# A change to a kernel

A Trainium2 kernel in raw Bass. Each change is traced through the code before it is run; then its result is given, and at the end why.

## The inputs

From the reference program:

~~~python
D_MODEL = 2048
BATCH = 1
SEQ = 256
DEPTH = 1
EPS = 1e-6
HEAD_DIM = 128
GLA_HEADS = 4
GLA_DK = 64
GLA_DV = 128
GLA_GATE_RANK = 16
GLA_TAU = 16.0
GLA_CHUNK = 64
DIL_HEADS = 12
DIL_PATTERNS = ((128, 1), (512, 4), (2048, 16))
ROPE_THETA = 500000.0
ROPE_DIM = HEAD_DIM // 4
MASK_VALUE = -1e30
PEER_HEADS = 8
PEER_NKEYS = 128
PEER_NEXPERTS = PEER_NKEYS * PEER_NKEYS
PEER_QDIM = 256
PEER_TOPK = 16
PEER_TOKEN_BLOCK = 128
GLA_QK_W = GLA_HEADS * GLA_DK
GLA_V_W = GLA_HEADS * GLA_DV
DIL_W = DIL_HEADS * HEAD_DIM
MIX_W = GLA_V_W + DIL_W
IN_SPLITS = (GLA_QK_W, GLA_QK_W, GLA_V_W, GLA_GATE_RANK, GLA_GATE_RANK, GLA_V_W, DIL_W, DIL_W, DIL_W)
IN_W = sum(IN_SPLITS)
DEPTH_2 = 2
EXPAND = 2
D_INNER = EXPAND * D_MODEL
PLE_DIM = 256
N_MIXERS = 2
POOL_WINDOWS = (2, 4, 8, 16)
N_POOL_GROUPS = len(POOL_WINDOWS)
POOL_GROUP_DIM = D_INNER // N_POOL_GROUPS
LRU_HEADS = 16
LRU_BLOCK = D_INNER // LRU_HEADS
CONV_WIDTH = 4
LRU_C = 8.0
RMS_EPS = 1e-6
def setup_inputs(seed=0):
    out = dict(first_inputs(seed))
    for name, value in second_inputs(seed + 1).items():
        if name != "x":
            out[name + "_2"] = value
    return out
def setup_inputs(seed=0):
    import zlib
    import numpy as np
    out = dict(_drawn_inputs(seed))
    spreads = {}
    factors = {'gla_bias_f': 3.072,
     'gla_bias_b': 2.828,
     'gla_out_g': 10.739,
     'q_norm_g': 6.163,
     'k_norm_g': 5.665,
     'conv_b_2': 3.192,
     'lru_ba_2': 61.381,
     'lru_bx_2': 36.427,
     'g_ple_in_2': 15.799,
     'norm2_g': 9.599,
     'g_post_2': 3.086,
     'pool_b_2': 3.018,
     'pool_scale_2': 4.132,
     'g_ple_out_2': 3.058}
    for name, (base, spread) in spreads.items():
        noise = np.random.default_rng([zlib.crc32(name.encode()), seed]).standard_normal(out[name].shape)
        drawn = base * np.exp(spread * noise) if base else spread * noise
        out[name] = jnp.asarray(drawn.astype(out[name].dtype))
    for name, factor in factors.items():
        out[name] = (out[name] * factor).astype(out[name].dtype)
    return out
~~~

## The kernel

This version passes the check below. Parts that the changes do not touch are left out, as marked.

~~~python
import itertools
import concourse.bass as bass
from concourse import mybir
F32 = mybir.dt.float32
FR = mybir.dt.float32r
U32 = mybir.dt.uint32
ALU = mybir.AluOpType
ACT = mybir.ActivationFunctionType
AX = mybir.AxisListType
T = 256
D = 2048
KD = 16
NRAW = 3
NSPL = 3
PARTS = [(0, 72), (72, 56)]
NB = 4
NC = 4
NQ = T // NB
NG = 16
NEG = -3.0e38
VECS = [
    ("norm1_g", 16), ("norm2_g", 16), ("gla_bias", 4), ("gla_out_g", 4), ("q_norm_g", 1), ("k_norm_g", 1),
# ... lines 23 to 26 left out
VOFF = {}
# ... lines 28 to 31 left out
NVEC = _n
SETS = {"logexp": "natural_log_exp_and_others", "gelu": "gelu_apprx_tanh_and_others",
        "sigmoid": "sigmoid_and_others"}
C_GLA = 0
C_ATT = C_GLA + 13
C_WO = C_ATT + 36
C_Q = C_WO + 16
# ... lines 39 to 42 left out
C_L = [C_U1 + 56]
C_O = [C_L[0] + 80]
C_E = [C_O[0] + 32]
C_G = [C_E[0] + 2]
# ... lines 47 to 50 left out
NCH = C_G[1] + 16
LEAD = [4, 7]
O_END = [[C_O[l] + (LEAD[l] + i if i < LEAD[l] else 2 * i + 1) for i in range(16)] for l in range(2)]
EXTRA = {C_WO + 3: 2, C_L[0] + 1: 0, C_G[0] + 1: 0, C_G[0] + 2: 1, C_L[1] + 1: 0, C_L[1] + 3: 1, C_G[1] + 1: 0, C_G[1] + 2: 1}
C_DOWN = [C_D0, C_D1]
C_UP = [C_U0, C_U1]
class Steps:
    def __init__(self, sem, names):
        self.sem, self.names, self.k = sem, list(names), 0
        self.value = {n: i + 1 for i, n in enumerate(self.names)}
        assert len(self.value) == len(self.names)
    def one(self, name):
        assert self.names[self.k] == name, (name, self.names[self.k])
        self.k += 1
        return 1
    def at(self, name):
        return self.value[name]
def build(nc, d, out):
    place = {"at": 640}
    def put(name, shape, dt=F32):
        size = 4
        for x in shape[1:]:
            size *= x
        t = nc.alloc_sbuf_tensor_at(name, shape, dt, offset=place["at"])
        place["at"] += (size + 31) // 32 * 32
        assert place["at"] <= 229368, (name, place["at"])
        return t
    def sem(name):
        return nc.alloc_semaphore(name)
    XT = put("XT", [128, KD, T])
    def stream():
        place["at"] += (704 - place["at"]) % 1024
    stream()
    A = put("A", [128, KD, 2, T], FR)
    place["at"] += 64
    RAW = put("RAW", [128, NRAW, 2048])
    WH = put("WH", [128, NSPL, 2048], FR)
    WL = put("WL", [128, NSPL, 2048], FR)
    VEC = put("VEC", [128, NVEC])
    ONES = put("ONES", [128, 128])
    IDENT = put("IDENT", [128, 128])
    SQ = put("SQ", [128, 2, T])
    R = put("R", [128, T])
    TMP = put("TMP", [128, 2, T])
# ... lines 95 to 97 left out
    M = put("M", [128, KD, 2, T], FR)
    MB = put("MB", [128, 2, T])
    GM = put("GM", [128, 2, 128])
    RC = put("RC", [32, 2, T])
    RP = put("RP", [32, 32])
    SCM = put("SCM", [128, T])
    UPW = put("UPW", [32, 512])
    GD = put("GD", [32, T])
    gla = [place["at"]]
    GQ = put("GQ", [128, 2, T])
    GK = put("GK", [128, 2, T])
    GV = put("GV", [128, 4, T])
    GR = put("GR", [128, 4, T])
    gla.append(place["at"])
    QKV = put("QKV", [128, 3, 3, T])
    BL = put("BL", [128, 4, 4])
    DC = put("DC", [128, 4, 4])
    gla.append(place["at"])
    VN = put("VN", [128, 4, 2, 128])
    KN = put("KN", [128, 4, 2, 128])
    SS = put("SS", [128, 4, 3, 128])
# ... lines 119 to 126 left out
    WX_HIGH = put("WX_HIGH", [128, 2048], FR)
# ... lines 128 to 130 left out
    WX_LOW = put("WX_LOW", [128, 2048], FR)
# ... lines 132 to 135 left out
    ACC = put("ACC", [128, T])
    place["at"] = base
    GA = put("GA", [128, 72, T])
    I1T = put("I1T", [128, T])
    I2T = put("I2T", [128, T])
    GTT = put("GTT", [128, T])
    IOTA = put("IOTA", [128, 128])
    peer = place["at"]
    TV = put("TV", [128, 2, 16, 16])
    TI = put("TI", [128, 2, 16, 16], U32)
    TF = put("TF", [128, 16, 16])
    BV = put("BV", [128, 8, 16])
    BPI = put("BPI", [128, 128], U32)
    BPX = put("BPX", [128, 2, 128], U32)
    BPF = put("BPF", [128, 2, 128])
    CD = put("CD", [128, 16, 16])
    IX = put("IX", [128, 3, 128])
    ES = SP8[:, 0, 0:16]
    OA = put("OA", [128, 2, NB, 128])
    OB = put("OB", [128, 2, NB, 128])
    place["at"] = peer
    stream()
    CO = put("CO", [128, NC, 2, T], FR)
    place["at"] = base
    P = put("P", [128, 2, 2, T], FR)
    PT = put("PT", [128, 2, T])
    Y = put("Y", [128, 32, 2, T], FR)
    late = place["at"]
    DD = put("DD", [128, 8, 2, T], FR)
    ZS = put("ZS", [128, 4, T])
    INV = put("INV", [128, 4, 16])
    UP = put("UP", [128, 3, 16 + T])
    place["at"] = late
    UCS = put("UCS", [128, 2, 4, T])
    ZBS = put("ZBS", [128, 2, 4, T])
    RG = put("RG", [128, 4, T])
    IG = put("IG", [128, 4, T])
    place["at"] = late
    OO = put("OO", [128, 16, T])
    place["at"] = base + 4096 + 2048
    YQ = put("YQ", [128, 32, 2, T])
    WX = []
    for x in range(2):
        place["at"] = base + 4096 + 2048 + 30720 * x + 64
        both = put(f"WX{x}", [128, 2, 2048], FR)
# ... lines 181 to 183 left out
    UQ = put("UQ", [128, 2, 4 + T])
    place["at"] = base + 4096 + 2048 + 49152
    EE = put("EE", [128, 16, T])
    BANK = [nc.alloc_psum_tensor(f"PS{i}", [128, 512], F32) for i in range(8)]
    QY = GA[:, 40:56, :]
    SK = GA[:, 32:40, :].rearrange("p n t -> p (n t)").rearrange("p (c k) -> p c k", c=16)
    SC = GA[:, 56:72, :].rearrange("p n t -> p (n t)").rearrange("p (a c k) -> p a c k", a=2, c=16)
    BB, LS, E1, E2 = (XT[:, 4 * i:4 * i + 4, :] for i in range(4))
    KS = LS
    XF = XT[:, :, :].rearrange("p k t -> p (k t)")
    ST = XF.rearrange("p (s j t) -> p s j t", s=2, t=NG)
    GRING = [x.rearrange("p (s g j t) -> p s g j t", s=2, g=T // NG, t=NG)
             for x in (XF, GA[:, 56:72, :].rearrange("p n t -> p (n t)"))]
    x_away = nc.dram_tensor("x_away", (128, KD * T), F32).ap()
    gates_away = nc.dram_tensor("gates_away", (128, T // NG, 128, NG), F32).ap()
    SM = TMP[:, :, :].rearrange("p s (a c) -> p s a c", a=2)
    SB = {0: SB0, 2: GA[:, 56:72, :], 4: OO, 6: EE, 8: OO}
    def vec(name, i=0, p0=0, p1=128):
        o = VOFF[name] + i
        return VEC[p0:p1, o:o + 1]
# ... lines 204 to 213 left out
    def down_part(p):
        return [down[j] for j in range(PARTS[p][0], sum(PARTS[p]))]
    def up_part(p):
        return [up[:, j, :] for j in range(PARTS[p][0], sum(PARTS[p]))]
# ... lines 218 to 235 left out
    W_HIGH, W_LOW, W_BEFORE, last_in = [], [], [], {}
    for c in range(NCH):
        s = ("extra", EXTRA[c]) if c in EXTRA else (c - sum(x < c for x in EXTRA)) % NSPL
        W_HIGH.append(WX[EXTRA[c]][0] if c in EXTRA else WH[:, s, :])
        W_LOW.append(WX[EXTRA[c]][1] if c in EXTRA else WL[:, s, :])
# ... lines 241 to 248 left out
    s_gout = [sem("gates_away_landed0"), sem("gates_away_landed1")]
    s_gin = [sem("gates_back_landed0"), sem("gates_back_landed1")]
    s_pt = [sem(f"p_landed{l}") for l in range(2)]
    s_raw = [sem(f"raw_landed{i}") for i in range(NRAW)]
    s_out = sem("out_landed")
    s_hi = sem("chunk_high_made")
    s_lo = sem("chunk_low_made")
    s_used = sem("chunk_used")
    s_ah, s_al = sem("a_high_made"), sem("a_low_made")
    s_sq = sem("square_made")
    s_acc = sem("squares_added")
    s_sum = sem("squares_summed")
    s_r = sem("r_made")
    s_sp8 = [sem("sp8_act"), sem("sp8_dve")]
# ... lines 263 to 265 left out
    s_zsig, s_zm = sem("z_sigmoid_made"), sem("z_multiplied")
    s_gsig, s_gm = sem("gate_sigmoid_made"), sem("gate_multiplied")
    s_om, s_eg, s_em = sem("o_scaled"), sem("e_times_gain"), sem("e_scaled")
    s_ev, s_eva = sem("evacuated_dve"), sem("evacuated_act")
    bank, need, EV, EVA = {}, {}, {}, {}
    held = {}
    def plan(key, b, by, value):
        bank[key], need[key] = b, held.get(b)
        held[b] = (by, value)
    n_ev = n_eva = 0
    def up_bank(p, q):
        return 4 * (1 - p) + q if q < 4 else 4 * p + (C_UP[p] + q) % 4
    acc0, acc1 = {}, {}
    for m in range(10):
        acc0[m] = acc1[m - 1] if m else 0
        acc1[m] = acc0[m] + (15 if m % 2 else 4)
    def plan_dve(key, b):
        nonlocal n_ev
        n_ev += 1
        EV[key] = n_ev
        plan(key, b, s_ev, n_ev)
    for c in range(C_GLA, C_WO):
# ... lines 288 to 322 left out
    PIECES = {"gate": [(0, 2), (2, 4), (4, 6), (6, 8), (8, 12), (12, 16)],
              "lru": [(0, 1), (1, 2), (2, 4), (4, 8), (8, 12), (12, 16)],
              "last": [(0, 4), (4, 8), (8, 12), (12, 14), (14, 16)]}
    UPD = {("gate", 0): 0, ("lru", 0): 6, ("gate", 1): 12, ("last", 1): 18}
    ENDS = [(12, 16, (i,)) for i in range(4)]
    POOL_ENTRY = [(0, 14, (0, 1)), (14, 16, (0,)), (14, 16, (1,)), (0, 16, (2,)), (0, 8, (3,)), "sums", (8, 16, (3,)),
                  (0, 16, (4,))]
    GATE_ENTRY = [(0, 4, (0,)), (0, 4, (1,)), (4, 8, (0, 1)), (0, 8, (2,)), (8, 12, (0, 1, 2)), (0, 12, (3,))] + ENDS + [
        (0, 5, (4,)), "sums", (5, 16, (4,))]
    LRU_ENTRY = [(0, 12, (0, 1, 2, 3))] + ENDS + [(0, 2, (4,)), "sums", (2, 16, (4,))]
    def two(names):
        return [[(x, h) for h in range(w, 12, 2) for x in names] for w in range(2)]
# ... lines 335 to 337 left out
    AP = [Steps(sem(f"att_pe{w}"), ap_n[w]) for w in range(2)]
    AA = [Steps(sem(f"att_act{w}"), aa_n[w]) for w in range(2)]
    AD = [Steps(sem(f"att_dve{w}"), ad_n[w]) for w in range(2)]
    GP = Steps(sem("gla_pe"), ["up", "vt0", "vt1", "kt0", "kt1"] + [(x, k) for k in range(3) for x in ("sp", "st")]
               + [(x, h) for h in range(4) for x in ("sc0", "sc1", "o", "ss")])
    GS = Steps(sem("gla_act"), ["abs", "exp", "ln", "E1", "E2", "DC", "vn0", "vn1", "kn0", "kn1"]
               + [(x, h) for h in range(4) for x in ("er", "ot", "sq", "ln", "rs")])
    GL = Steps(sem("gla_dve"), ["z", "ls0", "ls", "scan", "bl", "rv", "bb", "ks"]
# ... lines 346 to 349 left out
    TP = Steps(sem("topk_pe"), [("sc", q, a) for q in range(4) for a in range(2)] + [("tr", a) for a in range(2)])
    TS = Steps(sem("topk_act"), [("sc", q, a) for q in range(4) for a in range(2)]
               + [x for a in range(2) for x in (("ex", a), ("ix", a, 0), ("ix", a, 1), ("ix", a, 2))])
    TD = Steps(sem("topk_dve"), [(s, a, hc) for q in range(4) for a in range(2) for hc in range(4 * q, 4 * q + 4)
# ... lines 354 to 363 left out
    SETTLE = {C_WO + 4, C_Q + 3, C_D0 + 3, gate_at[1] + 2, gate_at[16] + 1, gate_at[33] + 2, gate_at[48] + 1,
# ... lines 365 to 388 left out
    ENTRY_LEAD = (5, 6, 6, 7)
    GATE_LEAD = {i: i + 3 + (i > 12) for i in range(4, 15)}
    s_silu = sem("silu_made")
    RECUR_END = [(0,), (1,), (2, 3), (4,), (5, 6), (7, 8)]
    L1 = Steps(sem("lru_dve"), ["u0"] + [(s, g, i) for g in range(8) for j in range(5)
                                         for s, i in (("lo", j - 1), ("c2", j), ("c1", j), ("c0", j)) if 0 <= i < 4])
    LA = Steps(sem("lru_act"), [(s, g, i) for g in range(8) for j in range(5)
                                for s, i in (("c3", j), ("hi", j - 1)) if 0 <= i < 4])
    RD = Steps(sem("recur_dve"), [(x, g) for g in range(8) for x in ("ui", "v", "us", "sc", "zy", "lo")])
    RA = Steps(sem("recur_act"), [(x, g) for g in range(8) for x in ("rg", "ig", "th", "ex", "q", "mx", "sr", "hi")])
    def sp_program(e):
        x4 = d["xt"].rearrange("p (k t) -> p k t", k=KD)
        def piece(i):
            e.dma_start(XT[:, 4 * i:4 * i + 4, :], x4[:, 4 * i:4 * i + 4, :]).then_inc(s_xt[i], 16)
        p2 = d["p_2"].rearrange("p (l k t) -> p l k t", l=2, k=2)
        piece(0)
        for c in range(NCH):
            if c >= NRAW:
                e.wait_ge(s_lo, c - NRAW + 1)
            e.dma_start(RAW[:, c % NRAW, :], order[c]).then_inc(s_raw[c % NRAW], 16)
            if c == 0:
                e.dma_start(VEC[:, :], d["vecs"][:, :]).then_inc(s_vec, 16)
# ... lines 411 to 414 left out
            if c == C_L[0] + 4:
                e.wait_ge(s_used, C_L[0])
                e.dma_start(INV[:, :, :], d["c_inv"].rearrange("p (g t) -> p g t", g=4)).then_inc(s_const["inv"], 16)
                e.dma_start(PT[:, :, :], p2[:, 0]).then_inc(s_pt[0], 16)
# ... lines 419 to 426 left out
    def block(e, ps, c, b, x, k, first, last):
        wh, wl = W_HIGH[c][:, b * 128:b * 128 + 128], W_LOW[c][:, b * 128:b * 128 + 128]
        e.matmul(ps, wh, x[:, k, 0, :], start=first, stop=False, skip_group_check=True)
        e.matmul(ps, wh, x[:, k, 1, :], start=False, stop=False, skip_group_check=True)
        return e.matmul(ps, wl, x[:, k, 0, :], start=False, stop=last, skip_group_check=True)
    def psum(key):
        return BANK[bank[key]][:, 0:T]
    def wait_bank(e, key):
        if need[key]:
            e.wait_ge(*need[key])
    def settle(e, b):
        for i in range(4):
            at = T + i % 2 * 128
            e.transpose(BANK[b][:, at:at + 128], IDENT[:, :], IDENT[:, :])
    def tile(e, c, x):
        wait_bank(e, c)
        e.wait_ge(s_lo, c + 1)
        if c in SETTLE:
            settle(e, bank[c])
        for b in range(16):
            ins = block(e, psum(c), c, b, x, b, b == 0, b == 15)
            if b == 15:
                ins.then_inc(s_used, 1)
            yield b
    def summed(e, m):
        if m == 0:
            e.wait_ge(s_const["ones"], 16)
        else:
            e.wait_ge(s_r, 2 * m - 1)
        if m == 2:
            e.wait_ge(s_ev, EV["up", 1, [up_bank(1, q) for q in range(8)].index(4)])
        e.wait_ge(s_acc, acc1[m])
        if m % 2:
            e.matmul(BANK[4][:, 0:T], ONES[:, :], ACC[:, :], start=True, stop=True).then_inc(s_sum, 1)
        else:
            for i in range(2):
                ins = e.matmul(BANK[4][:, 0:T], ONES[:, :], SB[m][:, i, :], start=(i == 0), stop=(i == 1))
            ins.then_inc(s_sum, 1)
    def entering(e, m, N, c0, steps):
        ready = -1
        for step in steps:
            if step == "sums":
                summed(e, m)
                continue
            k0, k1, tiles = step
            for k in range(k0, k1):
                for i in tiles:
                    if k == 0:
                        wait_bank(e, c0 + i)
                        e.wait_ge(s_lo, c0 + i + 1)
                    if k > ready:
                        e.wait_ge(s_al, 16 * N + k + 1)
                        ready = k
                    ins = block(e, psum(c0 + i), c0 + i, k, A, k, k == 0, k == 15)
                    if k == 15:
                        ins.then_inc(s_used, 1)
    def gla_pe(e, s):
# ... lines 484 to 525 left out
        if 12 <= s < 28:
# ... lines 527 to 557 left out
            if w == 2:
                e.wait_ge(GS.sem, GS.at(("sq", h)))
                e.matmul(BANK[3][:, 0:T], ONES[:, :], BB[:, h, :], start=True, stop=True).then_inc(
                    GP.sem, GP.one(("ss", h)))
    def att_pe(e, x, h):
        w, s = h % 2, h % 3
        if x == "p0":
# ... lines 565 to 575 left out
            e.matmul(BANK[5][:, :], ONES[:, :], A1[:, w].rearrange("p a t -> p (a t)"), start=True,
                     stop=True).then_inc(AP[w].sem, AP[w].one(("ss", h)))
        if x == "p1":
            e.wait_ge(AD[w].sem, AD[w].at(("nk", h)))
            e.wait_ge(s_const["rot"], 16)
            e.matmul(BANK[5][0:32, :], RP[:, :], QKV[0:32, s, 0:2, :].rearrange("p a t -> p (a t)"), start=True,
                     stop=True).then_inc(AP[w].sem, AP[w].one(("ro", h)))
        if x == "p2":
            e.wait_ge(AD[w].sem, AD[w].at(("r3", h)))
# ... lines 585 to 603 left out
    def pe_first(e):
        for i in range(2):
            e.wait_ge(s_lo, i + 1)
            for k in range(8):
                e.wait_ge(s_al, k + 1)
# ... lines 609 to 633 left out
    def pe_out(e):
        n = 0
        for i in range(3):
            e.wait_ge(s_lo, C_WO + i + 1)
            wait_bank(e, C_WO + i)
            if i == 0:
# ... lines 640 to 669 left out
    def pe_query(e):
        e.wait_ge(s_al, 16 + 15)
        for c in range(C_Q, C_Q + 16):
            for b in tile(e, c, A):
                if c == C_Q and b == 14:
                    summed(e, 1)
                    e.wait_ge(s_al, 32)
                if c >= C_Q + 4 and (c - C_Q) % 4 < 2 and b == 7:
                    topk_pe(e, (c - C_Q) // 4 - 1, (c - C_Q) % 4)
    def topk_pe(e, q, a):
        if q == 0 and a == 0:
            e.wait_ge(s_const["sub_keys"], 16)
        e.wait_ge(s_ev, EV[C_Q + 4 * q + 3])
        n = 2 * q + a
        if n >= 2:
            e.wait_ge(TS.sem, n - 1)
        for c in range(4):
            hc = 4 * q + c
            ins = e.matmul(BANK[5 + n % 2][:, c * 128:c * 128 + 128], QY[:, hc, a * 128:a * 128 + 128], SK[:, hc, :],
                           start=True, stop=True, skip_group_check=True)
        ins.then_inc(TP.sem, TP.one(("sc", q, a)))
    def topk_index_pe(e, a):
        e.wait_ge(TD.sem, TD.at(("g2", a)))
        e.wait_ge(TS.sem, TS.at(("ix", 0, 2) if a else ("sc", 3, 1)))
        for c in range(3):
            ins = e.transpose(BANK[7][:, c * 128:c * 128 + 128], IX[:, c, :], IDENT[:, :])
        ins.then_inc(TP.sem, TP.one(("tr", a)))
    def gates_pe(e, q):
        e.wait_ge(s_row, q + 1)
        e.wait_ge(s_col, q + 1)
        if q >= 2:
            e.wait_ge(s_gev, q - 1)
        for k in range(NB):
            ins = e.matmul(BANK[5 + q % 2][:, k * 128:k * 128 + 128], OA[:, q % 2, k, :], OB[:, q % 2, k, :],
                           start=True, stop=True, skip_group_check=True)
        ins.then_inc(s_gate, 1)
    def down_pe(e, p):
        for jj in range(PARTS[p][1]):
            c = C_DOWN[p] + jj
            qs = [q for q in range(NQ) if p == 0 and gate_at[q] == c]
            for b in tile(e, c, A):
                if p == 0 and jj < 2 and b == 7:
                    topk_pe(e, 3, jj)
                for a in range(2):
                    if p == 0 and c == topk_end[a] + 1 and b == 4:
                        topk_index_pe(e, a)
                if qs and b in (8, 14) and b // 14 < len(qs):
                    gates_pe(e, qs[b // 14])
    def up_pe(e, p):
        n = PARTS[p][1]
        for jj in range(n):
            c = C_UP[p] + jj
            e.wait_ge(s_lo, c + 1)
            e.wait_ge(s_cl, n_coef[p, jj])
            for dt in range(16):
# ... lines 725 to 733 left out
    def pe_peer(e):
        down_pe(e, 0)
        up_pe(e, 0)
        down_pe(e, 1)
        up_pe(e, 1)
    def pe_pool(e):
        c0 = C_L[0]
        entering(e, 2, 2, c0, POOL_ENTRY)
        for g in range(4):
            for x in range(20):
                c = c0 + 20 * g + x
                if x in (12, 13, 18, 19):
                    e.wait_ge(L0.sem, L0.at(("lo", g, 7)))
                    e.wait_ge(s_lo, c + 1)
                    for o in range(2):
                        wait_bank(e, (c, o))
# ... lines 750 to 755 left out
    def wait_y(e, l, k):
        if l == 0:
            e.wait_ge(L0.sem, L0.at(("ly", k // 8, k % 8)))
        else:
            e.wait_ge(RD.sem, RD.at(("lo", k // 4)))
    def pe_oproj(e, l):
        c0, n = C_O[l], LEAD[l]
        for hf in range(2):
            for i in range(n):
                c = c0 + n * hf + i
                if hf == 0:
                    wait_bank(e, ("o", l, i))
                    if l and i == 4:
                        e.wait_ge(RA.sem, RA.at(("ig", 7)))
                e.wait_ge(s_lo, c + 1)
                if hf == 0 and i == 1:
                    settle(e, bank["o", l, i])
# ... lines 773 to 777 left out
        for i in range(n, 16):
            wait_bank(e, ("o", l, i))
            for hf in range(2):
                c = c0 + 2 * i + hf
                e.wait_ge(s_lo, c + 1)
                for b in range(16):
                    ins = block(e, psum(("o", l, i)), c, b, Y, 16 * hf + b, hf == b == 0, hf == 1 and b == 15)
                ins.then_inc(s_used, 1)
    def pe_ple(e, l):
        for x in range(2):
            c = C_E[l] + x
            e.wait_ge(s_lo, c + 1)
            if x == 0:
                e.wait_ge(s_pl, l + 1)
# ... lines 792 to 800 left out
    def pe_gate(e, l):
        c0, m = C_G[l], 5 + 4 * l
        entering(e, m - 1, 3 + 2 * l, c0, GATE_ENTRY)
        for c in range(c0 + 5, c0 + 16):
            for _ in tile(e, c, A):
                pass
        summed(e, m)
    def pe_lru(e):
        c0 = C_L[1]
        entering(e, 6, 4, c0, LRU_ENTRY)
        for g in range(8):
            for x in range(9):
                c = c0 + 9 * g + x
                if x == 8:
                    e.wait_ge(s_lo, c + 1)
                    if g == 0:
                        e.wait_ge(s_r, 14)
# ... lines 818 to 848 left out
    def hi(e, c):
        e.wait_ge(s_raw[c % NRAW], 16 * (c // NRAW + 1))
        if W_BEFORE[c] is not None:
            e.wait_ge(s_used, W_BEFORE[c] + 1)
        if c == C_WO + 3:
            e.wait_ge(GL.sem, GL.at(("lo", 3)))
        if c == C_L[0] + 1:
            e.wait_ge(s_cl, n_coef[1, 23])
        for l in range(2):
            if c in (C_G[l] + 1, C_G[l] + 2):
                e.wait_ge(s_used, C_E[l])
        e.activation(W_HIGH[c], RAW[:, c % NRAW, :], ACT.Copy).then_inc(s_hi, 1)
    def hi_to(e, c):
        while at_hi["n"] <= min(c, NCH - 1):
            hi(e, at_hi["n"])
            at_hi["n"] += 1
    def square(e, m, k, src):
        if m % 2:
            if k >= 2:
                e.wait_ge(s_acc, acc0[m] + max(1, k - 2))
            dst = SQ[:, k % 2, :]
        else:
            dst = SB[m][:, k, :]
        e.activation(dst, src, ACT.Square).then_inc(s_sq, 1)
    def a_high(e, N, k, gain):
        if k == 0 and N:
            e.wait_ge(s_used, a_free[N])
        e.activation(A[:, k, 0, :], XT[:, k, :], ACT.Copy, scale=gain).then_inc(s_ah, 1)
    def norm(e, m, loaded=False):
        if not loaded:
            e.preload_act_table_set(SETS["logexp"])
        e.wait_ge(s_sum, m + 1)
        if m in r_last:
            e.wait_ge(*r_last[m])
        if m == 0:
            e.wait_ge(s_vec, 16)
        e.activation(R[:, :], BANK[4][:, 0:T], ACT.Ln, bias=vec("eps"), scale=1.0 / D).then_inc(s_r, 1)
        e.wait_ge(s_r, 2 * m + 1)
        e.activation(R[:, :], R[:, :], ACT.Exp, scale=-0.5).then_inc(s_r, 1)
# ... lines 888 to 953 left out
        def put_const(name, dst, src):
            e.dma_start(dst, src).then_inc(s_const[name], 16)
        def constants():
            put_const("ones", ONES[:, :], d["ones"][:, :])
            put_const("gla_up", UPW[:, :], d["gla_up"][:, :])
            put_const("scan", SCM[:, :], d["c_scan"][:, :])
            put_const("ident", IDENT[:, :], d["ident"][:, :])
            put_const("gmask", GM[:, :, :], d["c_gmask"].rearrange("p (a t) -> p a t", a=2))
            put_const("rot", RP[:, :], d["c_rot"][:, :])
            put_const("rope", RC[:, :, :], d["c_rope"].rearrange("p (a t) -> p a t", a=2))
            put_const("bias", MB[:, :, :], d["c_bias"].rearrange("p (a t) -> p a t", a=2))
# ... lines 965 to 1008 left out
        norm(e, 1, loaded=True)
    def act_query(e):
        e.wait_ge(s_al, 32)
        e.dma_start(x_away, XF).then_inc(s_xout, 16)
        e.wait_ge(s_used, C_Q)
        e.dma_start(IOTA[:, :], d["c_iota"][:, :]).then_inc(s_const["iota"], 16)
        e.dma_start(SK[:, :, :], d["sub_keys"].rearrange("p (c k) -> p c k", c=16)).then_inc(s_const["sub_keys"], 16)
        for c in range(C_Q, C_Q + 16):
            hi_to(e, c + 2)
            if c >= C_Q + 4 and (c - C_Q) % 4 < 2:
                topk_scores(e, (c - C_Q) // 4 - 1, (c - C_Q) % 4)
    def topk_scores(e, q, a):
        e.wait_ge(TP.sem, TP.at(("sc", q, a)))
        e.activation(SC[:, a, 4 * q:4 * q + 4, :], BANK[5 + a][:, :].rearrange("p (c k) -> p c k", c=4),
                     ACT.Copy).then_inc(TS.sem, TS.one(("sc", q, a)))
    def gates_out(e, q):
        w, s = q % 4, q // 4 % 2
        e.wait_ge(s_gate, q + 1)
        if w == 0 and q >= 8:
            e.wait_ge(s_gout[s], 16 * (q // 8))
        if q == 0:
            e.wait_ge(s_xout, 16)
        e.activation(ST[:, s, :, w * NB:w * NB + NB].rearrange("p j t -> p t j"),
                     BANK[5 + q % 2][:, :].rearrange("p (t j) -> p t j", t=NB), ACT.Copy).then_inc(s_gev, 1)
        if w == 3:
            e.wait_ge(s_gev, q + 1)
            e.dma_start(gates_away[:, q // 4, :, :], ST[:, s, :, :]).then_inc(s_gout[s], 16)
    def gates_in(e, p, r):
        p0, n = PARTS[p]
        s, before = r % 2, p0 + 8 * (r - 1)
        if r == 0:
            for x in range(2):
                e.wait_ge(s_gout[x], 16 * (T // NG // 2))
        if r >= 2:
            e.wait_ge(s_times, before)
        e.dma_start(GRING[p][:, s], gates_away[:, :, p0 + 8 * r:p0 + 8 * r + 8, :]).then_inc(s_gin[s], 16)
    def gelu(e, p, jj):
        c = C_DOWN[p] + jj
        e.wait_ge(s_ev, EV[c])
        if p == 0 and jj == 32:
            e.wait_ge(TP.sem, TP.at(("sc", 3, 1)))
        if p == 1:
            e.wait_ge(s_cl, n_coef[0, jj])
        if p == 0 and jj == 56:
            e.wait_ge(TD.sem, TD.at(("g2", 1)))
        e.activation(GA[:, jj, :], TMP[:, n_gelu[p, jj] % 2, :], ACT.Gelu_apprx_tanh).then_inc(s_gelu, 1)
# ... lines 1055 to 1081 left out
    def coef_hi(e, p, i):
        k = n_coef[p, i]
        e.wait_ge(s_times, PARTS[p][0] + i + 1)
        if k > NC:
            e.wait_ge(s_used, coef_used[k - NC])
        e.activation(CO[:, (k - 1) % NC, 0, :], GA[:, i, :], ACT.Copy).then_inc(s_ch, 1)
    def up_act(e, p):
        n = PARTS[p][1]
        for jj in range(n):
            if p == 0 or jj < n - 1:
                hi_to(e, C_UP[p] + jj + (3 if p == 1 and jj == n - 2 else 2))
            if jj + 3 < n:
                coef_hi(e, p, jj + 3)
            if jj % 8 == 4 and 2 <= jj // 8 + 2 < n // 8:
                gates_in(e, p, jj // 8 + 2)
            if p == 0 and jj == n - 4:
                e.wait_ge(s_times, n)
                e.dma_start(XF, x_away).then_inc(s_xback, 16)
    def act_peer(e):
        down_act(e, 0)
        up_act(e, 0)
        down_act(e, 1)
        up_act(e, 1)
    def act_softplus(e):
        lam = VEC[:, VOFF["lru_L_2"]:VOFF["lru_L_2"] + 32]
        e.wait_ge(s_vec, 16)
        e.activation(SP8[:, 1, :], lam, ACT.Abs).then_inc(s_sp8[0], 1)
        e.wait_ge(s_sp8[0], 1)
        e.activation(SP8[:, 0, :], SP8[:, 1, :], ACT.Exp, scale=-1.0).then_inc(s_sp8[0], 1)
        e.wait_ge(s_sp8[1], 1)
        e.activation(SP8[:, 2, :], SP8[:, 1, :], ACT.Ln).then_inc(s_sp8[0], 1)
    def act_pool(e):
        c0 = C_L[0]
# ... lines 1115 to 1126 left out
        norm(e, 2, loaded=True)
# ... lines 1128 to 1135 left out
    def act_oproj(e, l):
        c0, m = C_O[l], 3 + 4 * l
# ... lines 1138 to 1145 left out
                    e.wait_ge(s_used, C_E[0] + 2)
                e.activation(P[:, :, 0, :], PT[:, :, :], ACT.Copy).then_inc(s_ph, 1)
        for i in range(16):
            c = O_END[l][i]
            hi_to(e, c + 2)
            e.wait_ge(s_used, c + 1)
            e.activation(OO[:, i, :], psum(("o", l, i)), ACT.Copy, scale=vec("g_post_2", 16 * l + i))
            square(e, m, i, psum(("o", l, i)))
        e.preload_act_table_set(SETS["logexp"])
        hi_to(e, C_G[l])
        norm(e, m, loaded=True)
    def e_out(e, l, x):
        e.wait_ge(s_used, C_E[l] + x + 1)
        for q in range(4):
            e.activation(EE[:, 8 * x + 2 * q:8 * x + 2 * q + 2, :],
                         BANK[bank["e", l, x, q]][:, :].rearrange("p (a t) -> p a t", a=2), ACT.Copy).then_inc(s_eva, 1)
    def a_high_piece(e, N, done, k0, k1, gain):
        e.wait_ge(s_upd, done)
        for k in range(k0, k1):
            a_high(e, N, k, vec(gain[0], gain[1] + k))
    def act_ple(e, l):
        c0, N, gain = C_G[l], 3 + 2 * l, ("g_ple_in_2", 16 * l)
        def high(x):
            a_high_piece(e, N, UPD["gate", l] + x + 1, *PIECES["gate"][x], gain)
# ... lines 1170 to 1181 left out
    def act_gate(e, l):
        c0, m = C_G[l], 5 + 4 * l
        for k in range(KD):
            square(e, m - 1, k, XT[:, k, :])
        hi_to(e, c0 + 6)
        norm(e, m - 1)
        def sig(i):
            e.wait_ge(s_ev, EV[c0 + i])
            e.activation(TMP[:, i % 2, :], TMP[:, i % 2, :], ACT.Sigmoid).then_inc(s_gsig, 1)
        def sqr(i):
            e.wait_ge(s_gm, 16 * l + i + 1)
            square(e, m, i, EE[:, i, :])
        def gain(i):
            e.wait_ge(s_sq, 16 * m + i + 1)
            e.activation(EE[:, i, :], EE[:, i, :], ACT.Copy, scale=vec("g_ple_out_2", 16 * l + i)).then_inc(s_eg, 1)
        for i in range(16):
            if 4 <= i < 15:
                hi_to(e, c0 + GATE_LEAD[i])
            sig(i)
            if i:
                sqr(i - 1)
            if 0 < i < 15:
                gain(i - 1)
            if i == 14:
                hi_to(e, c0 + 19)
        sqr(15)
        norm(e, m)
        gain(14)
        gain(15)
        if l == 0:
            for x, (k0, k1) in enumerate(PIECES["lru"]):
                if x == 3:
                    hi_to(e, c0 + 20)
                a_high_piece(e, 4, UPD["lru", 0] + x + 1, k0, k1, ("g_pre_2", 16))
    def recur_act(e, g, x):
        if x == 0:
            e.wait_ge(s_used, C_L[1] + 9 * g + 9)
            if g:
                e.wait_ge(RD.sem, RD.at(("zy", g - 1)))
# ... lines 1221 to 1253 left out
        c0 = C_L[1]
# ... lines 1255 to 1275 left out
                    e.wait_ge(L1.sem, L1.at(("c0", g, x - 2)))
# ... lines 1277 to 1280 left out
    def act_program(e):
# ... lines 1282 to 1292 left out
        act_gate(e, 1)
    at_lo = {"n": 0}
    def lo(e, c):
        e.wait_ge(s_hi, c + 1)
        e.tensor_tensor(W_LOW[c], RAW[:, c % NRAW, :], W_HIGH[c].bitcast(F32), ALU.subtract).then_inc(s_lo, 1)
    def lo_to(e, c):
        while at_lo["n"] <= min(c, NCH - 1):
            lo(e, at_lo["n"])
            at_lo["n"] += 1
    def a_low(e, N, k, gain):
        e.wait_ge(s_ah, 16 * N + k + 1)
        e.scalar_tensor_tensor(A[:, k, 1, :], XT[:, k, :], gain, A[:, k, 0, :].bitcast(F32), ALU.mult,
                               ALU.subtract).then_inc(s_al, 1)
    def fold(e, m, i):
        S, w = SB[m], 4
        if i < 3:
            e.wait_ge(s_sq, 16 * m + 4 * i + 8)
            rest = S[:, 4 * i + 4:4 * i + 8, :]
        else:
            w, rest = 2, S[:, 2:4, :]
        if i:
            e.wait_ge(s_acc, acc0[m] + i)
        e.tensor_tensor(S[:, 0:w, :], S[:, 0:w, :], rest, ALU.add).then_inc(s_acc, 1)
    def add_square(e, m, k):
        e.wait_ge(s_sq, 16 * m + k + 1)
        if k == 1:
            e.wait_ge(s_sum, m - 1)
            e.tensor_tensor(ACC[:, :], SQ[:, 0, :], SQ[:, 1, :], ALU.add).then_inc(s_acc, 1)
        elif k > 1:
            e.wait_ge(s_acc, acc0[m] + k - 1)
            e.tensor_tensor(ACC[:, :], ACC[:, :], SQ[:, k % 2, :], ALU.add).then_inc(s_acc, 1)
    def gla_dve(e, s):
        B4 = BB[:, :, :].rearrange("p n (c j) -> p n c j", c=4)
        if s == 0:
            e.wait_ge(GP.sem, GP.at("up"))
            e.wait_ge(s_sq, 16)
            for n in range(4):
                ins = e.tensor_scalar(BB[:, n, :], BANK[3 + n // 2][:, (n % 2) * T:(n % 2) * T + T],
                                      vec("gla_bias", n), None, ALU.add)
            ins.then_inc(GL.sem, GL.one("z"))
        if s == 2:
            e.wait_ge(GS.sem, GS.at("ln"))
            e.scalar_tensor_tensor(BB[:, :, :], BB[:, :, :], 0.0, E2[:, :, :], ALU.min, ALU.subtract).then_inc(
                GL.sem, GL.one("ls0"))
            e.wait_ge(GL.sem, GL.at("ls0"))
# ... lines 1338 to 1385 left out
        if 12 <= s < 28:
# ... lines 1387 to 1404 left out
            if w == 3:
# ... lines 1406 to 1413 left out
                e.wait_ge(GL.sem, GL.at(("hi", h)))
                e.tensor_tensor(M[:, h, 1, :], ot, M[:, h, 0, :].bitcast(F32), ALU.subtract).then_inc(
                    GL.sem, GL.one(("lo", h)))
    def att_dve(e, x, h):
        w, s = h % 2, h % 3
        S, qk = AD[w], QKV[:, s, 0:2, :]
# ... lines 1420 to 1434 left out
        if x == "sm":
# ... lines 1436 to 1440 left out
            e.wait_ge(S.sem, S.at(("sm", h)))
            e.tensor_reduce(A5[:, w, 0], A1[:, w], AX.X, ALU.max, negate=True).then_inc(S.sem, S.one(("mx", h)))
        if x == "rc":
            e.wait_ge(AA[w].sem, AA[w].at(("e1", h)))
# ... lines 1445 to 1449 left out
        if x == "hi":
# ... lines 1451 to 1453 left out
            e.tensor_tensor(M[:, 4 + h, 1, :], BANK[7][:, 0:T], M[:, 4 + h, 0, :].bitcast(F32),
                            ALU.subtract).then_inc(S.sem, S.one(("lo", h)))
    def scaled(e, c, dst, m, p1=128):
        e.wait_ge(s_used, c + 1)
        e.wait_ge(s_r, 2 * m + 2)
        e.tensor_tensor(dst, psum(c)[0:p1], R[0:p1, :], ALU.mult).then_inc(s_ev, 1)
    def dve_first(e):
        lo_to(e, 0)
# ... lines 1462 to 1497 left out
    def dve_out(e):
# ... lines 1499 to 1508 left out
        for n in range(16):
            c = C_WO + n
            lo_to(e, c + (4 if n < 3 else 3 if n < 14 else 2))
            e.wait_ge(s_used, c + 1)
            e.tensor_tensor(XT[:, n, :], XT[:, n, :], psum(c), ALU.add).then_inc(s_ev, 1)
            e.wait_ge(s_ev, EV[c])
            gain = vec("norm2_g", n)
            e.tensor_scalar(A[:, n, 0, :], XT[:, n, :], gain, None, ALU.mult).then_inc(s_ah, 1)
            a_low(e, 1, n, gain)
            if n > 1:
                add_square(e, 1, n - 1)
        add_square(e, 1, 15)
    def dve_query(e, topk):
        for n in range(16):
            for _ in range(topk_at.count(C_Q + n)):
                next(topk)
            lo_to(e, C_Q + n + 2)
            scaled(e, C_Q + n, QY[:, n, :], 1)
    def topk_dve(e):
        def go(ins, name):
            return ins.then_inc(TD.sem, TD.one(name))
# ... lines 1530 to 1546 left out
        for a in range(2):
            EQ = SC[:, a].rearrange("p c k -> p (c k)").rearrange("p (c k) -> p c k", k=16)
# ... lines 1549 to 1607 left out
    def row_hot(e, q):
        if q >= 2:
            e.wait_ge(s_gate, q - 1)
        if q % 32 == 0:
            e.wait_ge(TS.sem, TS.at(("ix", q // 32, 2)))
        e.tensor_tensor(OA[:, q % 2, :, :], IOTA[:, :].unsqueeze(1).broadcast_to([128, NB, 128]),
                        I1T[:, q * NB:q * NB + NB].unsqueeze(2).broadcast_to([128, NB, 128]), ALU.is_equal)
        column_hot(e, q, NB - 1).then_inc(s_row, 1)
    def column_hot(e, q, k):
        tok = q * NB + k
        return e.tensor_scalar(OB[:, q % 2, k, :], IOTA[:, :], I2T[:, tok:tok + 1], GTT[:, tok:tok + 1],
                               ALU.is_equal, ALU.mult)
# ... lines 1620 to 1640 left out
    def gate_mult(e, p, i):
        r, s = i // 8, i // 8 % 2
        if i % 8 == 0:
            e.wait_ge(s_gin[s], 16 * n_gin[p, r])
        e.wait_ge(s_gelu, n_gelu[p, i])
        G = GA[:, i, :].rearrange("p (g t) -> p g t", t=NG)
        e.tensor_tensor(G, G, GRING[p][:, s, :, i % 8, :], ALU.mult).then_inc(s_times, 1)
    def coef_lo(e, p, i):
        k = n_coef[p, i]
        e.wait_ge(s_ch, k)
        e.tensor_tensor(CO[:, (k - 1) % NC, 1, :], GA[:, i, :], CO[:, (k - 1) % NC, 0, :].bitcast(F32),
                        ALU.subtract).then_inc(s_cl, 1)
    def up_dve(e, p):
        n = PARTS[p][1]
# ... lines 1655 to 1675 left out
    def dve_peer(e, topk):
        down_dve(e, 0, topk)
        assert next(topk, "end") == "end"
        up_dve(e, 0)
        down_dve(e, 1)
        up_dve(e, 1)
    def dve_softplus(e):
        lam = VEC[:, VOFF["lru_L_2"]:VOFF["lru_L_2"] + 32]
        E_, Y_, M_ = SP8[:, 0, :], SP8[:, 1, :], SP8[:, 2, :]
# ... lines 1685 to 1687 left out
        e.wait_ge(s_sp8[0], 3)
        e.scalar_tensor_tensor(E_, Y_, -1.0, E_, ALU.add, ALU.subtract).then_inc(s, 1)
        e.wait_ge(s, 2)
        e.reciprocal(Y_, Y_).then_inc(s, 1)
        e.wait_ge(s, 3)
        e.tensor_tensor(E_, E_, Y_, ALU.mult).then_inc(s, 1)
        e.wait_ge(s, 4)
        e.tensor_tensor(M_, M_, E_, ALU.subtract).then_inc(s, 1)
        e.tensor_scalar(Y_, lam, -1.0, 0.0, ALU.mult, ALU.max).then_inc(s, 1)
        e.wait_ge(s, 6)
# ... lines 1698 to 1702 left out
        c0 = C_L[0]
# ... lines 1704 to 1723 left out
    def pool_u(e, g, i, c):
# ... lines 1725 to 1735 left out
        e.scalar_tensor_tensor(TMP[:, s, :], UP[:, src, 16:16 + T], 1.0 / w, UP[:, 0, 16:16 + T], ALU.mult,
                               ALU.subtract).then_inc(L0.sem, L0.one(("df", g, i)))
        if g == i == 0:
            e.wait_ge(s_const["inv"], 16)
# ... lines 1740 to 1742 left out
        e.wait_ge(L0.sem, L0.at(("fx", g, i)))
        e.tensor_tensor(TMP[:, s, 0:16], UP[:, src, 16:32], UP[:, 0, 16:32], ALU.subtract).then_inc(
            L0.sem, L0.one(("fy", g, i)))
        e.wait_ge(L0.sem, L0.at(("fy", g, i)))
        e.tensor_copy(DD[:, i, 0, :], TMP[:, s, :]).then_inc(L0.sem, L0.one(("hi", g, i)))
        e.wait_ge(L0.sem, L0.at(("hi", g, i)))
        e.tensor_tensor(DD[:, i, 1, :], TMP[:, s, :], DD[:, i, 0, :].bitcast(F32), ALU.subtract).then_inc(
            L0.sem, L0.one(("lo", g, i)))
    def pool_y(e, g, i0, c):
        e.wait_ge(s_used, c + 1)
        for o in range(2):
# ... lines 1754 to 1763 left out
            e.wait_ge(L0.sem, L0.at(("hy", g, i)))
            e.tensor_tensor(Y[:, n, 1, :], TMP[:, s, :], Y[:, n, 0, :].bitcast(F32), ALU.subtract).then_inc(
                L0.sem, L0.one(("ly", g, i)))
    def dve_oproj(e, l):
        c0, m = C_O[l], 3 + 4 * l
        if l == 1:
            z_mult(e, 7, 3)
        for c in range(c0, C_E[l]):
            for i in range(1, 16):
                if O_END[l][i] + 2 == c:
                    add_square(e, m, i)
            lo_to(e, c + 2)
            if l == 1 and c - c0 < len(RECUR_END):
                for x in RECUR_END[c - c0]:
                    recur_dve(e, 7, x)
            if c == c0 + 3:
                e.wait_ge(s_ph, l + 1)
                e.tensor_tensor(P[:, :, 1, :], PT[:, :, :], P[:, :, 0, :].bitcast(F32), ALU.subtract).then_inc(s_pl, 1)
        add_square(e, m, 15)
    def dve_ple(e, l):
        def times_r(x):
            k0, k1 = PIECES["gate"][x]
            e.tensor_tensor(OO[:, k0:k1, :], OO[:, k0:k1, :], R[:, :].unsqueeze(1).broadcast_to([128, k1 - k0, T]),
                            ALU.mult).then_inc(s_om, 1)
        def to_x(x):
            k0, k1 = PIECES["gate"][x]
            e.wait_ge(s_om, 6 * l + x + 1)
            e.tensor_tensor(XT[:, k0:k1, :], XT[:, k0:k1, :], OO[:, k0:k1, :], ALU.add).then_inc(s_upd, 1)
        def lows(x):
            for k in range(*PIECES["gate"][x]):
                a_low(e, 3 + 2 * l, k, vec("g_ple_in_2", 16 * l + k))
        lo_to(e, C_G[l])
        e.wait_ge(s_r, 2 * (3 + 4 * l) + 2)
        for x in range(6):
            times_r(x)
            if x in (1, 3, 5):
                lows(x - 1)
            if x == 5:
                lo_to(e, C_G[l] + 3)
            to_x(x)
            if x in (1, 3):
                lows(x)
                lo_to(e, C_G[l] + (x + 1) // 2)
        lows(5)
        lo_to(e, C_G[l] + 4)
    def dve_gate(e, l):
        c0, m = C_G[l], 5 + 4 * l
        def mul(i):
            e.wait_ge(s_gsig, 16 * l + i + 1)
            e.tensor_tensor(EE[:, i, :], EE[:, i, :], TMP[:, i % 2, :], ALU.mult).then_inc(s_gm, 1)
        for i in range(4):
            fold(e, m - 1, i)
        lo_to(e, c0 + 6)
        for i in range(16):
            if i >= 2:
                e.wait_ge(s_gm, 16 * l + i - 1)
            scaled(e, c0 + i, TMP[:, i % 2, :], m - 1)
            if i:
                mul(i - 1)
            if i >= 3:
                add_square(e, m, i - 2)
            if 4 <= i < 15:
                lo_to(e, c0 + GATE_LEAD[i])
        mul(15)
        add_square(e, m, 14)
        add_square(e, m, 15)
        if l == 0:
            lo_to(e, c0 + 19)
        e.wait_ge(s_r, 2 * m + 2)
        stage = ("last", "lru")[l == 0]
        def lows(x):
            for k in range(*PIECES["lru"][x]):
                a_low(e, 4, k, vec("g_pre_2", 16 + k))
        for x, (k0, k1) in enumerate(PIECES[stage]):
            e.wait_ge(s_eg, 16 * l + k1)
            e.tensor_tensor(EE[:, k0:k1, :], EE[:, k0:k1, :], R[:, :].unsqueeze(1).broadcast_to([128, k1 - k0, T]),
                            ALU.mult).then_inc(s_em, 1)
            if l == 0 and x:
                lows(x - 1)
            e.wait_ge(s_em, 6 * l + x + 1)
            e.tensor_tensor(XT[:, k0:k1, :], XT[:, k0:k1, :], EE[:, k0:k1, :], ALU.add).then_inc(s_upd, 1)
        if l == 0:
            lows(5)
            lo_to(e, c0 + 20)
            for i in range(4):
                fold(e, 6, i)
            lo_to(e, c0 + 22)
    def recur_dve(e, g, x):
        S, UC, ZB = RD, UCS[:, g % 2], ZBS[:, g % 2]
# ... lines 1853 to 1873 left out
        if x == 8:
            e.wait_ge(RA.sem, RA.at(("hi", g)))
            e.tensor_tensor(Y[:, 4 * g:4 * g + 4, 1, :], ZB, Y[:, 4 * g:4 * g + 4, 0, :].bitcast(F32),
                            ALU.subtract).then_inc(S.sem, S.one(("lo", g)))
    def lru_conv(e, g, i):
        n = 4 * g + i
        UC, U = UCS[:, g % 2, i, :], UQ[:, n % 2, :]
        for k in (2, 1, 0):
            if k == 2:
                e.wait_ge(LA.sem, LA.at(("c3", g, i)))
            else:
                e.wait_ge(L1.sem, L1.at((f"c{k + 1}", g, i)))
            e.scalar_tensor_tensor(UC, U[:, 1 + k:1 + k + T], vec("conv_w_2", 32 * k + n), UC, ALU.mult,
                                   ALU.add).then_inc(L1.sem, L1.one((f"c{k}", g, i)))
    def lru_low(e, g, i):
        n = 4 * g + i
        e.wait_ge(LA.sem, LA.at(("hi", g, i)))
        e.tensor_tensor(Y[:, n, 1, :], UCS[:, g % 2, i, :], Y[:, n, 0, :].bitcast(F32), ALU.subtract).then_inc(
            L1.sem, L1.one(("lo", g, i)))
    def z_mult(e, g, i):
        e.wait_ge(s_zsig, 4 * g + i + 1)
        ZB = ZBS[:, g % 2, i, :]
        e.tensor_tensor(ZB, ZB, TMP[:, i % 2, :], ALU.mult).then_inc(s_zm, 1)
    def dve_lru(e):
        c0 = C_L[1]
# ... lines 1899 to 1934 left out
    def pool_program(e):
        e.wait_ge(s_const["iota"], 16)
        for q in range(NQ):
            if q >= 2:
                e.wait_ge(s_gate, q - 1)
            if q % 32 == 0:
                e.wait_ge(TS.sem, TS.at(("ix", q // 32, 2)))
            for k in range(NB - 1):
                ins = column_hot(e, q, k)
            ins.then_inc(s_col, 1)
# ... lines 1945 to 1951 left out
def _panels(np, w, kt=16):
    k, n = w.shape
    a = w.reshape(k // (kt * 128), kt, 128, n // 128, 128).transpose(3, 0, 2, 1, 4)
    return a.reshape(-1, 128, kt * 128)
def _layout(np, x):
    f = np.float32
    o = {}
    def col(v):
        v = np.asarray(v).reshape(-1)
        return v.reshape(-1, 128).T
    def tok(v):
        t, n = v.shape
        return v.T.reshape(n // 128, 128, t).transpose(1, 0, 2)
# ... lines 1965 to 2019 left out
    o["c_scan"] = np.tile((i % 64 != 0).astype(f), (128, 1))
    o["c_iota"] = np.tile(j.astype(f), (128, 1))
    o["c_inv"] = np.tile(np.concatenate([1.0 / np.minimum(i[:16] + 1, w) for w in (2, 4, 8, 16)]).astype(f), (128, 1))
    return {k: np.ascontiguousarray(v) for k, v in o.items()}
def kernel(**inputs):
# ... lines 2025 to 2029 left out
    d = {k: nc.dram_tensor("in_" + k, a.shape, mybir.dt.from_np(a.dtype), kind="ExternalInput").ap()
         for k, a in arrays.items()}
    out = nc.dram_tensor("out_0", (128, 4096), F32, kind="ExternalOutput").ap()
# ... lines 2033 to 2037 left out
~~~

## The check

Each version is built for the chip and then run in the instruction-level simulator with its race detector on. The run must end, and the outputs must be finite and agree with the reference within bounds. A version can fail by a data race, a semaphore race, a deadlock, NaN or inf, wrong values, a read of memory that it has not written, or a refusal by the build. The simulator fills memory that was never written with NaN and refuses most reads of bytes that still belong to an earlier tile.

## Change 1, to the kernel above

~~~diff
--- before.py
+++ after.py
@@ -252,6 +252,7 @@
     s_raw = [sem(f"raw_landed{i}") for i in range(NRAW)]
     s_out = sem("out_landed")
     s_hi = sem("chunk_high_made")
+    s_half = sem("half_chunk_low_made")
     s_lo = sem("chunk_low_made")
     s_used = sem("chunk_used")
     s_ah, s_al = sem("a_high_made"), sem("a_low_made")
@@ -278,7 +279,7 @@
     acc0, acc1 = {}, {}
     for m in range(10):
         acc0[m] = acc1[m - 1] if m else 0
-        acc1[m] = acc0[m] + (15 if m % 2 else 4)
+        acc1[m] = acc0[m] + (14 if m % 2 else 4)
     def plan_dve(key, b):
         nonlocal n_ev
         n_ev += 1
@@ -457,7 +458,9 @@
             e.wait_ge(s_ev, EV["up", 1, [up_bank(1, q) for q in range(8)].index(4)])
         e.wait_ge(s_acc, acc1[m])
         if m % 2:
-            e.matmul(BANK[4][:, 0:T], ONES[:, :], ACC[:, :], start=True, stop=True).then_inc(s_sum, 1)
+            e.matmul(BANK[4][:, 0:T], ONES[:, :], ACC[:, :], start=True, stop=False)
+            e.wait_ge(s_sq, 16 * m + 16)
+            e.matmul(BANK[4][:, 0:T], ONES[:, :], SQ[:, 1, :], start=False, stop=True).then_inc(s_sum, 1)
         else:
             for i in range(2):
                 ins = e.matmul(BANK[4][:, 0:T], ONES[:, :], SB[m][:, i, :], start=(i == 0), stop=(i == 1))
@@ -473,6 +476,9 @@
                 for i in tiles:
                     if k == 0:
                         wait_bank(e, c0 + i)
+                    if (c0, i) == (C_L[1], 3) and k == 0:
+                        e.wait_ge(s_half, 1)
+                    elif k == (8 if (c0, i) == (C_L[1], 3) else 0):
                         e.wait_ge(s_lo, c0 + i + 1)
                     if k > ready:
                         e.wait_ge(s_al, 16 * N + k + 1)
@@ -1149,8 +1155,11 @@
             c = O_END[l][i]
             hi_to(e, c + 2)
             e.wait_ge(s_used, c + 1)
+            if i == 15:
+                square(e, m, i, psum(("o", l, i)))
             e.activation(OO[:, i, :], psum(("o", l, i)), ACT.Copy, scale=vec("g_post_2", 16 * l + i))
-            square(e, m, i, psum(("o", l, i)))
+            if i < 15:
+                square(e, m, i, psum(("o", l, i)))
         e.preload_act_table_set(SETS["logexp"])
         hi_to(e, C_G[l])
         norm(e, m, loaded=True)
@@ -1195,17 +1204,20 @@
             e.wait_ge(s_sq, 16 * m + i + 1)
             e.activation(EE[:, i, :], EE[:, i, :], ACT.Copy, scale=vec("g_ple_out_2", 16 * l + i)).then_inc(s_eg, 1)
         for i in range(16):
-            if 4 <= i < 15:
+            if 4 <= i < 14:
                 hi_to(e, c0 + GATE_LEAD[i])
             sig(i)
-            if i:
+            if 0 < i < 15:
                 sqr(i - 1)
-            if 0 < i < 15:
+            if 0 < i < 14:
                 gain(i - 1)
             if i == 14:
+                hi_to(e, c0 + 18)
+                sqr(14)
                 hi_to(e, c0 + 19)
-        sqr(15)
-        norm(e, m)
+        e.preload_act_table_set(SETS["logexp"])
+        norm(e, m, loaded=True)
+        gain(13)
         gain(14)
         gain(15)
         if l == 0:
@@ -1299,6 +1311,11 @@
         while at_lo["n"] <= min(c, NCH - 1):
             lo(e, at_lo["n"])
             at_lo["n"] += 1
+    def lo_half(e, c, b):
+        e.wait_ge(s_hi, c + 1)
+        w = slice(1024 * b, 1024 * b + 1024)
+        e.tensor_tensor(W_LOW[c][:, w], RAW[:, c % NRAW, w], W_HIGH[c][:, w].bitcast(F32), ALU.subtract).then_inc(
+            s_lo if b else s_half, 1)
     def a_low(e, N, k, gain):
         e.wait_ge(s_ah, 16 * N + k + 1)
         e.scalar_tensor_tensor(A[:, k, 1, :], XT[:, k, :], gain, A[:, k, 0, :].bitcast(F32), ALU.mult,
@@ -1517,7 +1534,6 @@
             a_low(e, 1, n, gain)
             if n > 1:
                 add_square(e, 1, n - 1)
-        add_square(e, 1, 15)
     def dve_query(e, topk):
         for n in range(16):
             for _ in range(topk_at.count(C_Q + n)):
@@ -1769,7 +1785,7 @@
         if l == 1:
             z_mult(e, 7, 3)
         for c in range(c0, C_E[l]):
-            for i in range(1, 16):
+            for i in range(1, 15):
                 if O_END[l][i] + 2 == c:
                     add_square(e, m, i)
             lo_to(e, c + 2)
@@ -1779,7 +1795,6 @@
             if c == c0 + 3:
                 e.wait_ge(s_ph, l + 1)
                 e.tensor_tensor(P[:, :, 1, :], PT[:, :, :], P[:, :, 0, :].bitcast(F32), ALU.subtract).then_inc(s_pl, 1)
-        add_square(e, m, 15)
     def dve_ple(e, l):
         def times_r(x):
             k0, k1 = PIECES["gate"][x]
@@ -1818,17 +1833,22 @@
             if i >= 2:
                 e.wait_ge(s_gm, 16 * l + i - 1)
             scaled(e, c0 + i, TMP[:, i % 2, :], m - 1)
-            if i:
+            if 0 < i < 15:
                 mul(i - 1)
-            if i >= 3:
+            if 3 <= i < 15:
                 add_square(e, m, i - 2)
+            if i == 14:
+                mul(14)
+                add_square(e, m, 13)
             if 4 <= i < 15:
                 lo_to(e, c0 + GATE_LEAD[i])
+        add_square(e, m, 14)
         mul(15)
-        add_square(e, m, 14)
-        add_square(e, m, 15)
+        e.wait_ge(s_gm, 16 * l + 16)
+        e.wait_ge(s_sq, 16 * m + 15)
+        e.tensor_tensor(SQ[:, 1, :], EE[:, 15, :], EE[:, 15, :], ALU.mult).then_inc(s_sq, 1)
         if l == 0:
-            lo_to(e, c0 + 19)
+            lo_half(e, c0 + 19, 0)
         e.wait_ge(s_r, 2 * m + 2)
         stage = ("last", "lru")[l == 0]
         def lows(x):
@@ -1840,6 +1860,9 @@
                             ALU.mult).then_inc(s_em, 1)
             if l == 0 and x:
                 lows(x - 1)
+            if l == 0 and x == 2:
+                lo_half(e, c0 + 19, 1)
+                at_lo["n"] += 1
             e.wait_ge(s_em, 6 * l + x + 1)
             e.tensor_tensor(XT[:, k0:k1, :], XT[:, k0:k1, :], EE[:, k0:k1, :], ALU.add).then_inc(s_upd, 1)
         if l == 0:
~~~

### Trace

1. Hunks in order.
 - New semaphore `s_half`.
 - `acc1[m]` for odd m: 15 becomes 14 increments of `s_acc`.
 - `summed`, odd m: BANK[4] gets two matmuls, ACC then `SQ[:, 1, :]`, with a wait on `s_sq` between.
 - `entering`: tile 3 of C_L[1] waits `s_half` at k = 0 and `s_lo` at k = 8.
 - `act_oproj`: at i = 15 the square precedes the OO copy.
 - `act_gate`: sqr, gain and hi_to reordered; sqr(15) gone; table preload before norm.
 - `lo_half`: columns 0..1023 or 1024..2047 of a W_LOW chunk.
 - `dve_out`, `dve_oproj`: add_square for k = 15 removed.
 - `dve_gate`: mul(14) moved, DVE makes the square of EE 15 in `SQ[:, 1, :]`, chunk c0+19 is split.

2. Count of `s_acc`. `add_square` increments for k = 1..14, which is 14. In `dve_out`, n = 2..15 runs k = 1..14. In `dve_oproj`, `O_END[l][14] + 2` is C_O+29+2 = C_O+31, inside `range(c0, C_E[l])`, whose last value is C_O+31; k = 14 is therefore not lost. In `dve_gate`, i = 3..14 gives k = 1..12, then 13 at i = 14, then 14 after the loop. The recursion carries 14 into `acc0[m+1]`, which `fold` uses. The counts agree.

3. Is the sum complete? ACC holds squares 0..14. Square 15 goes to `SQ[:, 15 % 2]` = SQ 1, and `e.wait_ge(s_sq, 16 * m + 16)` precedes its matmul. The first has start=True, the second start=False over the same columns, with nothing between on the PE queue. By the Trainium skill's PSUM page a matmul without `first_mm` adds where the bits are set, which the first one did. The sum is right.

4. Can BANK[4] be entered too early now? The ACC matmul no longer awaits square 15. For m = 1, k = 14 is issued at n = 15 after the XT evacuation and `e.wait_ge(s_ev, EV[c])`, so every C_WO bank is evacuated. For all odd m, `s_r >= 2*m-1` still orders the previous norm's read before it.

5. New reader of SQ: does PE's read of SQ 1 get overwritten? The next odd m's square k = 1 has no `s_acc` wait. ACT has, however, passed `norm`'s `e.wait_ge(s_sum, m + 1)`, and `s_sum` is incremented by the SQ matmul itself. ACC is protected by `e.wait_ge(s_sum, m - 1)` at k = 1. Closed.

6. Gate, ACT side, l = 0, m = 5. At i = 1: sig(1), sqr(0), gain(0). At i = 13: hi_to(c0+17), sig(13), sqr(12), gain(12). At i = 14: sig(14), sqr(13), hi_to(c0+18), sqr(14), hi_to(c0+19). At i = 15: sig(15). Then norm, gain 13, 14, 15. Sixteen gains and fifteen ACT squares result; DVE makes the sixteenth increment.

7. Gate, DVE side. At i = 14: scaled(14), mul(13), add_square(12), mul(14), add_square(13), lo_to(c0+18). mul(14) needs sig(14), which needs only scaled(14). add_square(13) needs sqr(13), which needs mul(13) and `s_acc` at acc0+11. lo(c0+18) needs hi(c0+18), which waits on RAW (freed by lo(c0+15)) and a tile no later than those already done. sqr(14) needs `s_gm` 15 and acc0+12, both issued before add_square(13). At i = 15, scaled(15) overwrites TMP 1 after `s_gm` 14, so mul(13) has read it. add_square(14) follows sqr(14), then mul(15) follows sig(15). No cycle.

8. DVE's own square: `tensor_tensor(SQ[:, 1, :], EE 15, EE 15)` waits `s_gm` 16l+16, so EE 15 is written. The old SQ 1 is square 13, read by add_square(13), whose end add_square(14) awaited through acc0+13. Is `s_sq` raced by two engines? DVE waits 16m+15 first, and ACT increments again only after a norm that needs PE's 16m+16 wait. gain(15) rewrites EE 15 only after 16m+16. Operands are F32 in SBUF, legal for VectorE. No second meaning of any count appears.

9. Half chunk. c0+16 is C_L[1] if the left-out lines append it after the gate, which EXTRA and LRU_ENTRY fit, so c0+19 is C_L[1]+3, WX[1]. lo_to(c0+18) leaves `at_lo` at c0+19. Half 0 increments `s_half`; half 1 at x = 2 increments `s_lo` to c0+20, and `at_lo` becomes c0+20. PE reads columns k*128: k = 0..7 lies in half 0, k = 8 onward in half 1. Step (0, 12, ...) passes k = 0 and k = 8 once. RAW's slot is refilled after `s_lo` c0+20, which follows both halves on the DVE queue.

10. Could the split deadlock? Half 1 depends on `s_hi` c0+20, issued by ACT at i = 14, and precedes lows(2). PE at k = 8 needs lows(4), still later. Half 1 writes columns PE is not reading. Fine.

11. Order in `act_oproj`. For i = 15, `square(...)` increments `s_sq`, then the OO copy reads the same PSUM bank with no increment. If the plan for ("o", l, 15) releases the bank on `s_sq` 16m+16, a later PE write to it could overlap the copy, a data race. Previously the square came last. The plan entries (lines 288 to 322) and the `pe_ple` writes (792 to 800) are left out. Which key takes that bank next, and whether it also waits on a later ACT event (`s_r`, `s_eva`), is not printed. Any user ordered after `norm` is safe, since ScalarE is strict FIFO. This stays open.

12. OO 15 itself: DVE's `times_r` waits `s_r` 2m+2, from ACT work queued after the copy. Table sets: the logexp preload comes after sig(15), and the later gains are Copy, which needs no special set.

13. Weighing. Counts, sums, waits and the split chunk close. The riskiest access is the copy of o 15 out of its bank after its square has signalled; the printed `norm` closes it only for users that await `s_r` or later. No printed line demonstrates a conflicting write, so the forecast is a pass, with a data race on that bank as the main alternative.

Verdict before the run: it passes the check (chance of passing: 62 in 100).

### Result

The version failed with a data race.

~~~text
PsumBankConflict: PSUM bank conflict (core 0): PE WRITE(PS1) and the earlier Activation READ(PS1) both use PSUM bank 1, partitions 0-31, and nothing orders them: the earlier instruction is Activation instruction #1100 and engine PE is only synchronized with Activation instructions through #1099.
Prior Instruction I-35081 : ACT Activation out=[dt.float32@OO_116_set+3840:[[4096, 128], [1, 256]]] in=[dt.float32@PS1_set:[[512, 128], [1, 256]], 0, dt.float32@VEC_54_set+89:[[492, 128], [1, 1]], 0] func=ActivationFunctionType.Copy 
Current Instruction I-25216 :  PE Matmult wait:S[square_made]>=64 out=[dt.float32@PS1_set:[[512, 128], [1, 256]]] in=[dt.float32r@P_105_set:[[1024, 128], [1, 256]], dt.float32r@WH_52_set+3072:[[6144, 128], [1, 128]]] start_tensor_calc=True stop_tensor_calc=False tile_size=(128, 128) tile_position=(0, 0) 
~~~

## Trying a fix

Step 11 left this open. PE's write to PS1 waits `square_made` >= 64, which is 16 * 3 + 16, so the square of o 15 releases it, while Activation #1100, the OO copy, is unordered. A repair must signal that copy and let `pe_ple` await it.

~~~diff
--- before.py
+++ after.py
@@ -254,4 +254,5 @@
     s_hi = sem("chunk_high_made")
     s_half = sem("half_chunk_low_made")
+    s_ocopy = sem("o_copied")
     s_lo = sem("chunk_low_made")
     s_used = sem("chunk_used")
@@ -796,4 +797,5 @@
             if x == 0:
                 e.wait_ge(s_pl, l + 1)
+                e.wait_ge(s_ocopy, 16 * l + 16)
             for o in range(8):
                 if o % 2 == 0:
@@ -1158,5 +1160,6 @@
             if i == 15:
                 square(e, m, i, psum(("o", l, i)))
-            e.activation(OO[:, i, :], psum(("o", l, i)), ACT.Copy, scale=vec("g_post_2", 16 * l + i))
+            e.activation(OO[:, i, :], psum(("o", l, i)), ACT.Copy, scale=vec("g_post_2", 16 * l + i)).then_inc(
+                s_ocopy, 1)
             if i < 15:
                 square(e, m, i, psum(("o", l, i)))
~~~

Each layer adds sixteen increments, all from ACT in order, so 16 * l + 16 means that the copy of o 15 has ended before the PLE matmuls write. The early square stays. The copy needs only the finished o tile and earlier chunks, so no cycle is visible, though `act_oproj` is partly left out. The chief risks are a PE write to such a bank before this wait, one more semaphore, and a second fault in the gate reordering or the half chunk. Chance of passing: 80 in 100.

The patched version passed the check.

The pass confirms that awaiting `s_ocopy` orders PE's write after the copy; the patched version was not run on a chip. The patch cures the fault and keeps the early square. The wait at `x == 0` may hold PLE matmuls into other banks too, an overlap given up. The forecast's "earlier chunks" is false: `hi_to(e, c + 2)` precedes the last copy and reaches C_E[l] + 1. The fit with left-out PLE lines was assumed. The sentence that a repair "must signal that copy" is too strong: putting the square of o 15 back after the copy would also order it, at the price of the early square.

## Why change 1 failed

A wait on a count covers ACT only up to the instruction that made the increment. ScalarE's queue is strict FIFO, by the Trainium skill's PSUM page, so before the change the later square's signal also covered the copy.

The check runs in the simulator; that page says a TensorE write and a ScalarE read on one bank and quadrant at once raise `PSUM_COLLISION` and mostly give the reader wrong data.

The trace in hindsight. Step 11 found the place and left it open; step 13 then forecast a pass because "No printed line demonstrates a conflicting write". The bank's plan entry is not printed, so the release count could not be read outright. The printed lines still pointed to it: in `act_oproj` the copy had no `then_inc`, so the square's `s_sq` was the only signal of a PSUM read in that loop, and the old order made that signal last. In `pe_ple` neither printed wait, on `s_lo` or on `s_pl`, ordered the copy; the patched version adds one that does. Step 13's weighing should have ranked this above a pass.

Step 4 stands: in `dve_out`, `add_square` for k = 14 is issued at n = 15, after `e.wait_ge(s_ev, EV[c])`.

To carry over. When a change reorders two reads of one PSUM bank on an engine and only one carries the increment, check that the signalling one stays last or that the bank's next writer also waits for something that covers the other read, since a bank release on that count covers nothing issued after it.
